# A change to a kernel

A Trainium2 kernel in raw Bass. Each change is traced through the code before it is run; then its result is given, and at the end why.

## The inputs

From the reference program:

~~~python
D_MODEL = 1024
BATCH = 1
SEQ = 512
DEPTH = 1
CHUNK = 64
Q_BLOCK = 128
SB_HEADS = 8
SB_HEAD_DIM = 64
SB_WIDTH = SB_HEADS * SB_HEAD_DIM
RET_HEADS = 4
RET_KEY_DIM = 128
RET_VALUE_DIM = 128
RET_QK_WIDTH = RET_HEADS * RET_KEY_DIM
RET_V_WIDTH = RET_HEADS * RET_VALUE_DIM
D_FF = 4 * D_MODEL
RMS_EPS = 1e-6
GN_EPS = 1e-5
ROPE_BASE = 10000.0
SPLIT_SIZES = (SB_WIDTH, SB_WIDTH, SB_WIDTH,
               RET_QK_WIDTH, RET_QK_WIDTH, RET_V_WIDTH, RET_V_WIDTH,
               D_MODEL, D_MODEL)
SPLIT_POINTS = tuple(int(p) for p in np.cumsum(SPLIT_SIZES)[:-1])
W_IN_COLS = int(sum(SPLIT_SIZES))
kernel_name = "sandwich_macaron_stickbreak_retention_hybrid"
_drawn_inputs = setup_inputs
def setup_inputs(seed: int = 0) -> dict:
    key = jax.random.key(seed)
    ks = jax.random.split(key, 20)
    def dense(k, fan_in, fan_out):
        return jax.random.normal(k, (DEPTH, fan_in, fan_out), jnp.float32) * fan_in ** -0.5
    def gain(k):
        return 1.0 + 0.02 * jax.random.normal(k, (DEPTH, D_MODEL), jnp.float32)
    return {
        "x": jax.random.normal(ks[0], (BATCH, SEQ, D_MODEL), jnp.float32),
        "g_ffn1_pre": gain(ks[1]),
        "g_ffn1_post": gain(ks[2]),
        "w_ffn1_gate": dense(ks[3], D_MODEL, D_FF),
        "w_ffn1_up": dense(ks[4], D_MODEL, D_FF),
        "w_ffn1_down": dense(ks[5], D_FF, D_MODEL),
        "g_mix_pre": gain(ks[6]),
        "w_in": dense(ks[7], D_MODEL, W_IN_COLS),
        "w_proj_sb": dense(ks[8], SB_WIDTH, D_MODEL),
        "w_proj_ret": dense(ks[9], RET_V_WIDTH, D_MODEL),
        "w_out": dense(ks[10], D_MODEL, D_MODEL),
        "g_mix_post": gain(ks[11]),
        "g_ffn2_pre": gain(ks[12]),
        "g_ffn2_post": gain(ks[13]),
        "w_ffn2_gate": dense(ks[14], D_MODEL, D_FF),
        "w_ffn2_up": dense(ks[15], D_MODEL, D_FF),
        "w_ffn2_down": dense(ks[16], D_FF, D_MODEL),
    }
def setup_inputs(seed=0):
    import zlib
    import numpy as np
    out = dict(_drawn_inputs(seed))
    spreads = {}
    factors = {'g_ffn1_pre': 2.904,
     'g_ffn1_post': 4.391,
     'g_mix_post': 11.022,
     'g_ffn2_pre': 19.849,
     'g_ffn2_post': 33.831}
    for name, (base, spread) in spreads.items():
        noise = np.random.default_rng([zlib.crc32(name.encode()), seed]).standard_normal(out[name].shape)
        drawn = base * np.exp(spread * noise) if base else spread * noise
        out[name] = __import__('jax').numpy.asarray(drawn.astype(out[name].dtype))
    for name, factor in factors.items():
        out[name] = (out[name] * factor).astype(out[name].dtype)
    return out
~~~

## The kernel

This version passes the check below. Parts that the changes do not touch are left out, as marked.

~~~python
from contextlib import ExitStack
import numpy as np
import concourse.bass as bass
from concourse import mybir
ALU = mybir.AluOpType
ACT = mybir.ActivationFunctionType
F32 = mybir.dt.float32
F32R = mybir.dt.float32r
P = 128
T = 512
D = 1024
KD = D // P
TT = T // P
# ... lines 14 to 20 left out
UNIT = KD * P
SLOTS = 4
AHEAD = 2
HALF = T // 2
KH = KD // 2
PRODUCTS = 7
NG = NF // 2
PE_ORDER = (1, 2, 6, 7, 5, 4, 3)
SPLIT_ORDER = (1, 2, 7, 6, 5, 4, 3)
DOWN_ORDER = (1, 7, 6, 4, 5, 2, 3)
DOWN_UNITS = 8
CHUNKS = 4
LEFT = 3
PLACE = {7: 0, 5: 1, 4: 2, 3: 3, 1: 4, 2: 5, 6: 6}
RAW11, RAW21, RAW12, RAW22 = range(4)
FIRST_SPLITS = ((RAW11, 0, UNIT), (RAW21, 0, UNIT // 2), (RAW21, UNIT // 2, UNIT // 2), (RAW12, 0, UNIT // 2),
                (RAW12, UNIT // 2, UNIT // 2), (RAW22, 0, UNIT // 2), (RAW22, UNIT // 2, UNIT // 2))
FIRST_FREE = {1: 5, 2: 5, 6: 6}
def made(p, m):
    return p * PRODUCTS + PE_ORDER.index(m) + 1
def splits(p, m):
    return p * PRODUCTS + SPLIT_ORDER.index(m) + 1
U_UP1 = 0
U_DOWN1 = U_UP1 + PRODUCTS * NG
U_V = U_DOWN1 + PRODUCTS * DOWN_UNITS
U_HEADS = U_V + 8
U_MERGE = U_HEADS + 5 * PAIRS
U_OUT = U_MERGE + 4 * KD
U_UP2 = U_OUT + KD
U_DOWN2 = U_UP2 + PRODUCTS * NG
# ... lines 51 to 57 stand in the diff
CONST_BYTES = 2080
LINE = 2048
def constants():
    p = np.arange(P)
# ... lines 62 to 117 left out
    events, at = fill[:lead], lead
# ... lines 119 to 127 left out
        at = upto
# ... lines 129 to 143 left out
def build(nc, x, gains, w_gate1, w_up1, w_down1, w_in, w_proj_sb, w_proj_ret, w_out,
          w_gate2, w_up2, w_down2, const, decay_t, rope_t, x_mid, out):
    with ExitStack() as ctx:
# ... lines 147 to 149 left out
        def place(name, shape, dt=F32, at=None):
            size = -(-int(np.prod(shape[1:])) * 4 // 32) * 32
            off = top[0] if at is None else at
            if at is None:
                top[0] += size
            assert off + size <= ARENA, (name, off + size)
            return nc.alloc_sbuf_tensor_at(name, shape, dt, offset=base + off), off + size
# ... lines 157 to 163 left out
        x_tok, _ = place("x_tok", [P, TT, D])
        h_at = top[0]
        h_hi, _ = place("h_hi", [P, KD, T], F32R)
        h_lo, _ = place("h_lo", [P, KD, T], F32R)
        w_raw, _ = place("w_raw", [P, SLOTS, UNIT])
# ... lines 169 to 177 left out
        act, ea = place("act", [P, 2, 2, NG, HALF], at=act_at)
# ... lines 179 to 183 left out
        assert e == h_at
        a1_hi, e = place("a1_hi", [P, KD, HALF], F32R, at=h_at)
# ... lines 186 to 192 left out
        s3_hi, e = place("s3_hi", [P, KH, HALF], F32R, at=ea)
# ... lines 194 to 197 left out
        m1_c, e = place("m1_c", [P, T], at=e1)
        u2_c, e = place("u2_c", [P, T], at=e)
        assert e <= small_at
# ... lines 201 to 208 stand in the diff
            l_lo.append(place(f"l_lo{i}", [P, CHUNKS, HALF], F32R, at=e + UNIT * 4)[0])
            e += 2 * UNIT * 4
        assert e <= act_at
        d_m1, e = place("d_m1", [P, 2, T], at=ea)
# ... lines 213 to 215 left out
        assert e <= small_at
# ... lines 217 to 220 left out
        b22_hi, e = place("b22_hi", [P, UNIT], F32R, at=e)
        a21_hi, e = place("a21_hi", [P, KH, HALF], F32R, at=act_at + quarter + 4096)
        b22_lo, e = place("b22_lo", [P, UNIT], F32R, at=act_at + quarter + 12288)
# ... lines 224 to 263 left out
        ps = ctx.enter_context(nc.psum_tensor("ps", [P, 8, T], F32))
        def sem(name):
            return ctx.enter_context(nc.semaphore(name))
        raw_full = [sem(f"raw_full{i}") for i in range(SLOTS)]
        w_hi_done, w_lo_done, unit_done = sem("w_hi_done"), sem("w_lo_done"), sem("unit_done")
        ident_in, const_in, tables_in = sem("ident_in"), sem("const_in"), sem("tables_in")
        x_in = [sem(f"x_in{t}") for t in range(TT)]
        g_in = [sem(f"g_in{i}") for i in range(6)]
        y_ready, y_squared, y_std, y_rstd, y_scaled, x_done = (
            sem("y_ready"), sem("y_squared"), sem("y_std"), sem("y_rstd"), sem("y_scaled"), sem("x_done"))
        x_squared, x_std, x_rstd, xn_done, xt_done, h_hi_done, h_lo_done = (
            sem("x_squared"), sem("x_std"), sem("x_rstd"), sem("xn_done"), sem("xt_done"), sem("h_hi_done"),
            sem("h_lo_done"))
        silu_done, a_done = sem("silu_done"), sem("a_done")
        f_sum, l_hi_done, l_lo_done = sem("f_sum"), sem("l_hi_done"), sem("l_lo_done")
        r_load = [sem(f"r_load{q}") for q in range(DOWN_UNITS)]
        r_full = [sem(f"r_full{q}") for q in range(DOWN_UNITS)]
# ... lines 281 to 288 stand in the diff
        t_done, copied, summed = sem("t_done"), sem("copied"), sem("summed")
        x_left = [sem("x_left0"), sem("x_left1")]
        v_ready, v_copied = sem("v_ready"), sem("v_copied")
        q_hi_done, q_lo_done, rope_mul, rope_done, g_copied = (
            sem("q_hi_done"), sem("q_lo_done"), sem("rope_mul"), sem("rope_done"), sem("g_copied"))
        z_ready, l_step, sp_raw, sp_ready, cum_done, s_done = (
            sem("z_ready"), sem("l_step"), sem("sp_raw"), sem("sp_ready"), sem("cum_done"), sem("s_done"))
# ... lines 296 to 302 stand in the diff
            sem("gn_copied"), sem("gn_squared"), sem("gn_var"), sem("gn_std"))
        gate_abs, gate_exp, gate_ln, gate_log, gate_scaled, gate_made = (
            sem("gate_abs"), sem("gate_exp"), sem("gate_ln"), sem("gate_log"), sem("gate_scaled"), sem("gate_made"))
        gn_v, or_hi_done, or_lo_done = sem("gn_v"), sem("or_hi_done"), sem("or_lo_done")
        sig_done, tm_done, m_done, m_hi_done, m_lo_done = (
            sem("sig_done"), sem("tm_done"), sem("m_done"), sem("m_hi_done"), sem("m_lo_done"))
        out_stored = sem("out_stored")
# ... lines 310 to 338 left out
        def unit_cols(u):
            return half_units(u - U_MERGE) if U_MERGE <= u < U_OUT else UNIT
        def bank_pair(t):
            return ps[:, 2 * t:2 * t + 2, :]
        def tok(t):
            return slice(t * P, (t + 1) * P)
# ... lines 345 to 352 left out
        def bank_cols(bank):
            return ps[:, bank, :].rearrange("p (f t) -> p f t", f=2)
        def left_of(m, c):
# ... lines 356 to 362 stand in the diff
            return ps[:, first:first + 3:2, :]
        N_T = 4 * (NG - 1)
        T_ORDER = (7, 6, 4, 5)
# ... lines 366 to 370 left out
        def _(sp_eng):
            def load(u, slot, src, cols=UNIT):
                sp_eng.wait_ge(w_lo_done, u - (SLOTS - 1))
                dst = w_raw[:, slot, 0:cols].rearrange("p (k c) -> p k c", k=src.shape[1])
                sp_eng.dma_start(dst, src).then_inc(raw_full[slot], 16)
# ... lines 376 to 381 left out
            def ffn_loads(fi, u0, wg, wu, wd, x_src):
# ... lines 383 to 387 left out
                def fetch(slot, src, used=None):
                    if used is not None:
                        sp_eng.wait_ge(*used)
                    dst = w_raw[:, slot, :].rearrange("p (k c) -> p k c", k=src.shape[1])
                    sp_eng.dma_start(dst, src).then_inc(raw_full[slot], 16)
# ... lines 393 to 397 left out
                for slot in range(SLOTS):
                    wait(sp_eng, w_lo_done, u0 - SLOTS + slot + 1)
# ... lines 400 to 402 left out
                if fi:
                    for t in range(TT):
                        sp_eng.wait_ge(x_done, TT + t + 1)
                        sp_eng.dma_start(x_mid[tok(t), :], x_tok[:, t, :]).then_inc(x_left[t // 2], 16)
# ... lines 407 to 410 left out
                def down_block(m, q):
                    j, d = m
                    return wd.rearrange("(g j p) c -> p g j c", j=2, p=P)[:, 2 * q:2 * q + 2, j, d * T:(d + 1) * T]
                def sum_load(m, q):
                    dst = d_sum[:, q, :].rearrange("p (g c) -> p g c", g=2)
                    sp_eng.dma_start(dst, down_block(m, q)).then_inc(r_load[q], 16)
                sp_eng.wait_ge(t_done, (fi + 1) * N_T)
                def m1_load(i):
                    dst = d_m1_raw[i][:, :].rearrange("p (g c) -> p g c", g=2)
                    sp_eng.dma_start(dst, down_block((0, 0), SLOTS + i)).then_inc(m1_in[i], 16)
                fetch(RAW11, down_block((0, 0), RAW11))
                fetch(RAW21, down_block((0, 0), RAW21))
                sp_eng.wait_ge(comb_done, 8 * fi + 8)
                m1_load(0)
                sp_eng.wait_ge(unit_done, ud - PRODUCTS + PE_ORDER.index(2) + 1)
                for q in range(4):
                    sum_load((0, 1), q)
                fetch(RAW12, down_block((0, 0), RAW12))
                fetch(RAW22, down_block((0, 0), RAW22), (w_lo_done, ud))
                sp_eng.wait_ge(unit_done, ud - PRODUCTS + PE_ORDER.index(7) + 1)
                m1_load(1)
                m1_load(2)
                sp_eng.wait_ge(unit_done, ud - PRODUCTS + PE_ORDER.index(5) + 1)
                sum_load((0, 1), 4)
                sum_load((0, 1), 5)
                sp_eng.wait_ge(unit_done, ud - PRODUCTS + PE_ORDER.index(4) + 1)
# ... lines 437 to 459 stand in the diff
                    fetch(q % SLOTS, down_block((1, q // DOWN_UNITS), q % DOWN_UNITS), (w_lo_done, u + q - SLOTS + 1))
            def first_tile(t):
                sp_eng.dma_start(x_tok[:, t, :], x[tok(t), :]).then_inc(x_in[t], 16)
# ... lines 463 to 466 left out
            u = U_V
# ... lines 468 to 472 left out
            sp_eng.wait_ge(unit_done, U_V)
            sp_eng.dma_start(decay[:, :, :], decay_t).then_inc(tables_in, 16)
            for t in range(TT):
                sp_eng.wait_ge(x_done, t + 1)
                sp_eng.dma_start(x_mid[tok(t), :], x_tok[:, t, :]).then_inc(x_spilled, 16)
            sp_eng.wait_ge(unit_done, U_V + 6)
# ... lines 479 to 487 left out
            sp_eng.wait_ge(x_spilled, 16 * TT)
            sp_eng.wait_ge(s_done, len(sb_tiles))
            sp_eng.wait_ge(gn_v, 2 * PAIRS)
            for t in range(TT):
                sp_eng.dma_start(x_tok[:, t, :], x_mid[tok(t), :]).then_inc(x_back, 16)
# ... lines 493 to 499 left out
            for t in range(TT - 1):
                sp_eng.wait_ge(x_done, 2 * TT + t + 1)
                sp_eng.dma_start(out[tok(t), :], x_tok[:, t, :]).then_inc(out_stored, 16)
            for half in range(2):
                sp_eng.wait_ge(x_done, 3 * TT + half)
                cs = slice(half * T, (half + 1) * T)
                sp_eng.dma_start(out[tok(TT - 1), cs], x_tok[:, TT - 1, cs]).then_inc(out_stored, 16)
            sp_eng.wait_ge(out_stored, 16 * (TT + 1))
        @block.tensor
        def _(pe):
            def evacuated(f):
                kind, p = FILLS[f]
                if kind in ("q", "k"):
                    pe.wait_ge(q_lo_done, 2 * p + "qk".index(kind) + 1)
# ... lines 514 to 607 left out
            def pair(fi, u0, p, par, second=False):
# ... lines 609 to 633 left out
                pe.wait_ge(w_lo_done, p * PRODUCTS + (n0 + 5))
# ... lines 635 to 638 left out
                pe.wait_ge(w_lo_done, p * PRODUCTS + (n0 + 6))
                pe.wait_ge(copied, p * 3 + (c0 + 3))
                product_of(4, B_DOWN)
                pe.wait_ge(w_lo_done, p * PRODUCTS + (n0 + 7))
# ... lines 643 to 656 left out
            def down_unit(fi, ud, u, tiles=(0, 1), last=False):
# ... lines 658 to 660 left out
                first = m in (1, 7, 6) and q == 0
                for g in range(2):
                    cols = slice(g * T, (g + 1) * T)
                    for tile in tiles:
                        o, at = ps[:, down_banks(m)[tile], :], slice(tile * P, (tile + 1) * P)
                        sh, sl = lh[:, 2 * (q % 2) + g, at], ll[:, 2 * (q % 2) + g, at]
                        pe.matmul(o, sh, wh[:, cols], start=first and g == 0, stop=False, skip_group_check=True)
# ... lines 668 to 670 left out
            def down(fi, u0, between):
                ud = u0 + PRODUCTS * NG
                for n in range(PRODUCTS * CHUNKS):
                    m = DOWN_ORDER[n // CHUNKS]
                    if n % CHUNKS == 0:
# ... lines 676 to 678 left out
                        elif m == 4:
                            pe.wait_ge(d_copied, 2 * fi + 2)
                        elif m == 5:
                            pe.wait_ge(d_summed, 4 * fi + 2)
# ... lines 683 to 689 stand in the diff
                            pe.wait_ge(w_lo_done, ud + u + 1)
                            down_unit(fi, ud, u, last=m in (3, 4) and u % DOWN_UNITS == DOWN_UNITS - 1
                                      ).then_inc(unit_done, 1)
                    else:
                        for tile in range(2):
                            for u in (2 * n, 2 * n + 1):
                                if tile == 0:
                                    pe.wait_ge(w_lo_done, ud + u + 1)
# ... lines 698 to 700 left out
                            if tile == 0:
                                mm.then_inc(y_half, 1)
# ... lines 703 to 719 left out
            def values_sb(t):
                pe.wait_ge(h_lo_done, TT + t + 1)
                for j in range(4):
                    u = U_V + j
                    if t == 0:
                        pe.wait_ge(w_lo_done, u + 1)
# ... lines 726 to 733 left out
            def values_r(j, tiles, last):
                u = U_V + 4 + j
                pe.wait_ge(w_lo_done, u + 1)
# ... lines 737 to 872 left out
            for k in range(KD - LAST):
                pe.wait_ge(w_lo_done, U_OUT + k + 1)
# ... lines 875 to 884 left out
            def last_out(t, halves=(0, 1)):
                if halves == (0, 1):
                    for k in range(KD - LAST, KD):
                        if t == 0:
                            pe.wait_ge(w_lo_done, U_OUT + k + 1)
# ... lines 890 to 914 left out
        def _(act_eng):
            act_eng.dma_start(cst[:, 0:MEAN], const[:, 0:MEAN]).then_inc(ident_in, 16)
            act_eng.preload_act_table_set("sqrt_and_others")
            def split(u, slot, turn, cols=UNIT):
                act_eng.wait_ge(raw_full[slot], turn * 16 + 16)
                wait(act_eng, unit_done, u - (SLOTS - 1))
                act_eng.activation(w_hi[slot][:, 0:cols], w_raw[:, slot, 0:cols], ACT.Copy).then_inc(w_hi_done, 1)
            def split_u(u):
                if u < U_END:
                    split(u, u % SLOTS, raw_turn(u), unit_cols(u))
            def y_spread(n, t, last_unit=None):
# ... lines 926 to 933 stand in the diff
                    act_eng.wait_ge(unit_done, last_unit + 1)
                first = n != 1 and t >= 2
                cs = slice(T if first else 0, D)
                act_eng.activation(JUNK[(1, 2, 1)[n]][:, cs], bank_pair(t).rearrange("p b c -> p (b c)")[:, cs], ACT.Square,
                                   accum_out=ssq[:, t:t + 1]).then_inc(y_squared, 1)
                if first:
                    act_eng.wait_ge(y_first, n + t - 1)
                act_eng.wait_ge(y_squared, TT * n + t + 1)
                act_eng.activation(std[:, t:t + 1], ssq[:, t:t + 1], ACT.Sqrt,
                                   bias=v_sum[:, 1, t:t + 1] if first else cst[:, EPS:EPS + 1], scale=1.0 / D
# ... lines 944 to 959 left out
            def stream_hi(n, t):
# ... lines 961 to 965 left out
                else:
                    act_eng.wait_ge(xn_done, TT * n + 2)
                    if n:
                        act_eng.wait_ge(x_left[0], 32)
                    act_eng.activation(a21_hi[:, :, tok(t - 2)], block_of(n, t, 0), ACT.Copy)
                    act_eng.activation(a22_hi[:, :, tok(t - 2)], block_of(n, t, 1), ACT.Copy).then_inc(h_hi_done, 1)
# ... lines 972 to 975 left out
            def head_hi():
                act_eng.wait_ge(raw_full[RAW11], 16)
# ... lines 978 to 987 left out
            def weights_hi(fi, u0, p, m):
                slot = PLACE[m]
# ... lines 990 to 994 left out
                else:
                    sum_made(fi, p, m)
                    act_eng.activation(w_hi[slot][:, :], w_sum[slot][:, :], ACT.Copy).then_inc(w_hi_done, 1)
            def return_wait(u0, p, m):
                if isinstance(p, int) and p == 1:
                    wait(act_eng, unit_done, u0 + FIRST_FREE.get(m, PLACE[m] + 1 - SLOTS))
                else:
                    act_eng.wait_ge(unit_done, p * PRODUCTS + (u0 + PE_ORDER.index(m) + 1 - PRODUCTS))
            def sum_made(fi, p, m):
                act_eng.wait_ge(t_done, p * 4 + (fi * N_T + T_ORDER.index(m) - 3))
            def first_hi(fi, u0, i):
# ... lines 1006 to 1008 left out
                act_eng.wait_ge(raw_full[raw], raw_turn(u0) * 16 + 16)
# ... lines 1010 to 1027 left out
            def keep_m7(fi, u0, p):
                act_eng.wait_ge(unit_done, p * PRODUCTS + (u0 + 4))
                if isinstance(p, int) and p == 1:
                    act_eng.wait_ge(comb_done, 8 * fi + 8)
                else:
                    act_eng.wait_ge(a_done, p * 2 + (NF * fi - 1))
                act_eng.activation(m7_c[:, :], ps[:, B_DOWN, :], ACT.Copy).then_inc(copied, 1)
# ... lines 1035 to 1038 left out
            def ffn(fi, u0, between):
                ud = u0 + PRODUCTS * NG
                c0 = N_SUMS * fi - 3
                def turn_of(p, par, last=False, first=False):
                    if first:
                        keep_m1(fi, u0, p, par)
                    weights_hi(fi, u0, p, 5)
                    weights_hi(fi, u0, p, 4)
                    if first:
                        keep_u2(fi, u0, p, par)
                    else:
# ... lines 1050 to 1055 stand in the diff
                        keep_u2(fi, u0, p, par)
                    if last:
# ... lines 1058 to 1064 stand in the diff
                        unit_hi(fi, ud, 1)
                    else:
                        weights_hi(fi, u0, p + 1, 7)
                        weights_hi(fi, u0, p + 1, 6)
# ... lines 1069 to 1079 left out
                turn_of(1, 1, first=True)
                with act_eng.Fori(1, NG // 2 - 1) as turn:
# ... lines 1082 to 1086 left out
                for n in range(1, PRODUCTS * CHUNKS):
# ... lines 1088 to 1096 left out
                    if n == 5:
                        act_eng.wait_ge(unit_done, ud + DOWN_UNITS)
                        act_eng.activation(d_m1[:, :, :], bank_two(4), ACT.Copy).then_inc(d_copied, 1)
                    if n == 9:
                        act_eng.wait_ge(unit_done, ud + 2 * DOWN_UNITS)
                        act_eng.activation(d_m7[:, :, :], bank_two(0), ACT.Copy).then_inc(d_copied, 1)
                    between(n)
            def chunk_hi(fi, ud, n):
                ph, c = divmod(n, CHUNKS)
                m = DOWN_ORDER[ph]
                act_eng.wait_ge(unit_done, ud + 2 * (n - LEFT) + 2 if n >= LEFT else ud - PRODUCTS + n + 1)
                if m == 1:
                    act_eng.wait_ge(a_done, NF * fi + 2 * CHUNKS * (c + 1))
                elif m in (7, 6, 5, 3):
                    act_eng.wait_ge(f_sum, 16 * fi + CHUNKS * (7, 6, 5, 3).index(m) + c + 1)
                act_eng.activation(l_hi[n % LEFT][:, :, :], left_of(m, c), ACT.Copy).then_inc(l_hi_done, 1)
            def unit_hi(fi, ud, u):
                ph, q = divmod(u, DOWN_UNITS)
                m = DOWN_ORDER[ph]
                act_eng.wait_ge(unit_done, ud + u - (SLOTS - 1))
                if m == 1 and q >= SLOTS:
# ... lines 1118 to 1124 stand in the diff
                    if m == 5:
                        act_eng.wait_ge(t1_made, DOWN_UNITS * fi + q + 1)
                        src = t1_at(q)
                    else:
                        act_eng.wait_ge(r_full[q], 48 * fi + 16 * ph)
                        src = d_sum[:, q, :]
                act_eng.activation(w_hi[u % SLOTS][:, :], src, ACT.Copy).then_inc(w_hi_done, 1)
            def negate(ud, q):
                act_eng.wait_ge(w_lo_done, ud + DOWN_ORDER.index(7) * DOWN_UNITS + q + 1)
                act_eng.activation(d_sum[:, q, :], d_sum[:, q, :], ACT.Copy, scale=-1.0).then_inc(r_neg, 1)
# ... lines 1135 to 1150 left out
            def first_channels(n):
                act_eng.wait_ge(unit_done, (U_V if n == 0 else U_END) - DOWN_UNITS)
# ... lines 1153 to 1175 left out
            def split_v(j):
                act_eng.wait_ge(raw_full[j % SLOTS], raw_turn(U_V + j) * 16 + 16)
# ... lines 1178 to 1339 left out
        def _(dve):
# ... lines 1341 to 1430 left out
            def weights_lo(fi, u0, p, m):
                slot = PLACE[m]
# ... lines 1433 to 1470 left out
            def sum_t4(fi, u0, p):
                dve.wait_ge(t_done, p * 4 + (fi * N_T - 2))
                free(u0, p, 4)
                dve.wait_ge(raw_full[RAW21], p * 16 + (raw_turn(u0) * 16 + 16))
                dve.tensor_tensor(w_sum[PLACE[4]][:, :], w_raw[:, RAW21, :],
                                  w_sum[PLACE[6]][:, :], ALU.subtract).then_inc(t_done, 1)
            def gate_first(u0, p, copies):
                dve.wait_ge(copied, copies)
                dve.wait_ge(unit_done, p * PRODUCTS + (u0 + PE_ORDER.index(2) + 1))
                dve.tensor_tensor(m1_c[:, :], m1_c[:, :], ps[:, B_M2, :], ALU.add).then_inc(summed, 1)
            def up_second(u0, p, par, copies):
                dve.wait_ge(copied, copies)
                dve.wait_ge(unit_done, p * PRODUCTS + (u0 + PE_ORDER.index(5) + 1))
                dve.tensor_tensor(m7_c[:, :], m7_c[:, :], ps[:, B_UP[par], :], ALU.add).then_inc(summed, 1)
            def gate_second(u0, p):
                dve.wait_ge(unit_done, p * PRODUCTS + (u0 + PE_ORDER.index(4) + 1))
                dve.tensor_tensor(u2_c[:, :], u2_c[:, :], ps[:, B_DOWN, :], ALU.add).then_inc(summed, 1)
# ... lines 1488 to 1492 left out
            def gated_first(u0, p, par, silus):
                a = act[:, :, 0, p, :]
                dve.wait_ge(silu_done, silus)
                dve.wait_ge(unit_done, p * PRODUCTS + (u0 + PE_ORDER.index(3) + 1))
# ... lines 1497 to 1502 left out
            def ffn(fi, u0, between):
                ud = u0 + PRODUCTS * NG
                c0, s0 = N_SUMS * fi - 3, 2 * NG * fi
                def turn_of(p, par, last=False, first=False):
# ... lines 1507 to 1509 left out
                    if first:
                        gate_first(u0, p, p * 3 + (c0 + 1))
                    weights_lo(fi, u0, p, 4)
                    if first:
# ... lines 1514 to 1521 left out
                    if last:
                        chunk_lo(fi, 0)
                        unit_lo(ud, 0)
# ... lines 1525 to 1535 stand in the diff
                        sum_t1(fi, u0, p + 1)
                    gated_second(p, p * 2 + (s0 + 2), p * 3 + (c0 + 2))
                    gated_first(u0, p, par, p * 2 + (s0 + 1))
# ... lines 1539 to 1551 left out
                turn_of(1, 1, first=True)
                with dve.Fori(1, NG // 2 - 1) as turn:
                    i = turn * 2
# ... lines 1555 to 1558 left out
                for n in range(PRODUCTS * CHUNKS):
# ... lines 1560 to 1562 left out
                        unit_lo(ud, 2 * n)
                        unit_lo(ud, 2 * n + 1)
                    if n < 3 * CHUNKS:
# ... lines 1566 to 1573 stand in the diff
                    if n == 13:
                        dve.wait_ge(unit_done, ud + 3 * DOWN_UNITS)
                        dve.tensor_tensor(d_u2[:, :, :], d_m1[:, :, :], bank_two(5), ALU.add).then_inc(d_summed, 1)
                    if n == 17:
                        dve.wait_ge(unit_done, ud + 4 * DOWN_UNITS)
                        dve.wait_ge(d_summed, 4 * fi + 2)
                        dve.tensor_tensor(bank_two(0), d_u2[:, :, :], bank_two(0), ALU.add).then_inc(d_summed, 1)
                    if n == 21:
                        dve.wait_ge(unit_done, ud + 5 * DOWN_UNITS)
# ... lines 1583 to 1588 stand in the diff
                dve.wait_ge(l_hi_done, PRODUCTS * CHUNKS * fi + n + 1)
                dve.tensor_tensor(l_lo[n % LEFT][:, :, :], left_of(DOWN_ORDER[ph], c),
                                  l_hi[n % LEFT][:, :, :].bitcast(F32), ALU.subtract).then_inc(l_lo_done, 1)
            def unit_lo(ud, u):
                ph, q = divmod(u, DOWN_UNITS)
                src = d_sum[:, q, :]
                if DOWN_ORDER[ph] == 1 and q >= SLOTS:
                    src = d_m1_raw[q - SLOTS][:, :]
                elif DOWN_ORDER[ph] in (1, 2, 3):
                    src = w_raw[:, q % SLOTS, :]
                elif DOWN_ORDER[ph] == 5:
                    src = t1_at(q)
                dve.wait_ge(w_hi_done, ud + u + 1)
# ... lines 1602 to 1617 stand in the diff
                split_before = PRODUCTS * CHUNKS * fi
                wait(dve, f_sum, 16 * fi + n + 1 - CHUNKS if step else 0)
                if step == 0:
                    dve.wait_ge(a_done, NF * fi + 2 * CHUNKS * (c + 1))
                    dve.tensor_tensor(a21, a21, a11, ALU.subtract).then_inc(f_sum, 1)
                elif step == 1:
                    dve.wait_ge(l_lo_done, split_before + CHUNKS + c + 1)
                    dve.tensor_tensor(a21, a21, a22, ALU.subtract).then_inc(f_sum, 1)
                elif step == 2:
                    dve.wait_ge(l_lo_done, split_before + c + 1)
                    dve.tensor_tensor(a11, a21, a11, ALU.add).then_inc(f_sum, 1)
# ... lines 1629 to 1644 stand in the diff
                    dve.wait_ge(g_in[G_PRE_MIX], 16)
                    into_stream(0, 1, G_POST1, 0.5)
                    normalise(1, 0, G_PRE_MIX)
                if n == 24:
                    normalise(1, 1, G_PRE_MIX)
                if n == 27:
                    stream_lo(1, 0)
                    stream_lo(1, 1)
                    first_half(0, 2, G_POST1)
# ... lines 1654 to 1660 stand in the diff
                    into_stream(2, 1, G_POST2, 0.5)
                if n == 27:
                    first_half(2, 2, G_POST2)
                    first_half(2, 3, G_POST2)
# ... lines 1665 to 1683 left out
            def split_v(j):
                dve.wait_ge(w_hi_done, U_V + j + 1)
                dve.tensor_tensor(w_lo[v_slot(j)][:, :], w_raw[:, j % SLOTS, :], w_hi[v_slot(j)][:, :].bitcast(F32),
# ... lines 1687 to 1696 stand in the diff
            into_stream(0, 3, G_POST1, 0.5)
            split_v(5)
            normalise(1, 3, G_PRE_MIX)
# ... lines 1700 to 1706 left out
            split_u(U_V + 6)
            split_u(U_V + 7)
            split_u(U_HEADS)
            split_u(U_HEADS + 1)
            def centre_v(t):
                if t < TT - 1:
                    dve.wait_ge(v_ready, TT - 1 + t + 1)
                else:
                    dve.wait_ge(unit_done, U_V + 8)
                vals = ps[:, 2 * t + 1, :].rearrange("p (h c) -> p h c", c=RD)
                dve.tensor_reduce(v_sum[:, t, :], vals, axis=mybir.AxisListType.X, op=ALU.add).then_inc(v_summed, 1)
                dve.wait_ge(v_summed, t + 1)
                dve.scalar_tensor_tensor(out=v_r[:, t, :].rearrange("p (h c) -> p h c", c=RD),
                                         in0=v_sum[:, t, :].unsqueeze(2).broadcast_to([P, RH, RD]), scalar=-1.0 / RD,
                                         in1=vals, op0=ALU.mult, op1=ALU.add).then_inc(v_centred, 1)
# ... lines 1722 to 1725 left out
            for ev in chain_first(events):
# ... lines 1727 to 1794 left out
                elif ev[0] == "gn_e":
# ... lines 1796 to 1798 left out
                    dve.scalar_tensor_tensor(out=gate, in0=g_r[:, :], scalar=0.0, in1=gate, op0=ALU.min,
                                             op1=ALU.subtract).then_inc(gate_log, 1)
# ... lines 1801 to 1804 left out
                    dve.scalar_tensor_tensor(out=gn_t[:, :], in0=gn_t[:, :], scalar=-0.5, in1=gate, op0=ALU.mult,
                                             op1=ALU.add).then_inc(gate_scaled, 1)
# ... lines 1807 to 1816 left out
            def merge(d, par, waits, first=0):
# ... lines 1818 to 1829 left out
                dve.tensor_tensor(tm[:, par, 0, :], tm[:, par, 0, :], tm[:, par, 1, :], ALU.add).then_inc(m_done, 1)
                dve.wait_ge(m_hi_done, d + 1)
                dve.tensor_tensor(m_lo[:, d, :], tm[:, par, 0, :], m_hi[:, d, :].bitcast(F32), ALU.subtract
                                  ).then_inc(m_lo_done, 1)
            merge(0, 0, False, first=2)
            merge(1, 1, False)
            with dve.Fori(1, KD // 2) as turn:
                d = turn * 2
                for par in range(2):
                    merge(d + par, par, True)
            for k in range(AHEAD, KD):
                split_u(U_OUT + k)
# ... lines 1842 to 1848 stand in the diff
            into_stream(1, 1, G_POST_MIX, 1.0)
            normalise(2, 1, G_PRE2)
            into_stream(1, 2, G_POST_MIX, 1.0)
# ... lines 1852 to 1855 left out
            normalise(2, 3, G_PRE2)
            stream_lo(2, 2)
            stream_lo(2, 3)
# ... lines 1859 to 1866 stand in the diff
        def _(pool):
            def weight_sums(fi, ud, wd):
# ... lines 1869 to 1875 stand in the diff
                            pool.wait_ge(w_lo_done, ud + DOWN_ORDER.index(6) * DOWN_UNITS + q + 1)
                        src = wd.rearrange("(g j p) c -> p g j c", j=2, p=P)[:, 2 * q:2 * q + 2, j, d * T:(d + 1) * T]
                        pool.dma_start(d_sum[:, q, :].rearrange("p (g c) -> p g c", g=2), src, accum_op=ALU.add
                                       ).then_inc(r_full[q], 16)
            weight_sums(0, U_DOWN1, w_down1)
            nl = nw = 0
            for ev in events:
                if ev[0] == "z" and ev[1][1] == 0:
# ... lines 1884 to 1889 left out
                    for hh in range(2 if b > 0 else 0):
                        pool.wait_ge(sp_ready, nl + hh + 1)
                        wait(pool, cum_lo_done, cum_count(nl + hh - 2))
                        first = cum[:, hh, (b - 1) * P:b * P]
                        if b == TT - 1:
                            pool.tensor_copy(first, sp[:, hh, 0:P]).then_inc(cum_done, 1)
                        else:
                            pool.tensor_copy(first, sp[:, hh, 0:P])
                            pool.tensor_tensor(cum[:, hh, b * P:T - P], cum[:, hh, b * P:T - P],
                                               sp[:, hh, P:T - b * P], ALU.add).then_inc(cum_done, 1)
# ... lines 1900 to 1930 left out
~~~

## The check

Each version is built for the chip and then run in the instruction-level simulator with its race detector on. The run must end, and the outputs must be finite and agree with the reference within bounds. A version can fail by a data race, a semaphore race, a deadlock, NaN or inf, wrong values, a read of memory that it has not written, or a refusal by the build. The simulator fills memory that was never written with NaN and refuses most reads of bytes that still belong to an earlier tile. The race detector takes semaphore waits and drains, with what follows from them, as order. Queue order serves between TensorE's matmuls and transposes, except in the row-tile case below; on another engine it does not order a compute instruction's write after an earlier compute instruction's read, whatever the distance. It also counts as data races, when nothing orders them, two engines on one PSUM bank and 32-partition quadrant, reads included; two matmuls from different row tiles of one tiling mode into one bank and quadrant; and two Pool instructions in which different Q7 cores both read or both write the same 16 partitions, the cores being counted from each operand's start partition. A wait on an engine's compute instruction covers its earlier compute instructions. Most reads of SBUF or PSUM bytes last written under another tensor's name are refused, padding included.

## Change 1, to the kernel above

~~~diff
--- before.py
+++ after.py
@@ -51,7 +51,7 @@
 U_END = U_DOWN2 + PRODUCTS * DOWN_UNITS
 def raw_turn(u):
     return (u // SLOTS - (PRODUCTS - SLOTS) * NG // SLOTS * ((u >= U_DOWN1) + (u >= U_DOWN2))
-            - 5 * ((u >= U_V) + (u >= U_END)))
+            - 9 * ((u >= U_V) + (u >= U_END)))
 C_QSB, C_KSB, C_VSB, C_QR, C_KR, C_VR, C_GR, C_GATE_SB, C_GATE_RET = 0, 4, 8, 12, 16, 20, 24, 28, 36
 IDENT, EPS, MEAN, NEG_TRI, NEG_ONES = 0, 128, 130, 258, 386
 CONST_COLS = 514
@@ -201,8 +201,8 @@
         d_sum, e = place("d_sum", [P, DOWN_UNITS, UNIT], at=h_at)
         d_m1_raw = [place(f"d_m1_raw{i}", [P, UNIT], at=at)[0] for i, at in
                     enumerate((ea + 3 * UNIT * 4, ea, ea + UNIT * 4, 0))]
-        d_t1, e = place("d_t1", [P, DOWN_UNITS // 2, UNIT], at=0)
-        assert e <= h_at
+        d_t1 = [place(f"d_t1_{q}", [P, UNIT], at=at)[0] for q, at in
+                ((4, ea + 3 * UNIT * 4), (5, 2 * UNIT * 4), (6, 3 * UNIT * 4), (7, ea + 4 * UNIT * 4))]
         l_hi, l_lo, e = [], [], mix_at
         for i in range(LEFT):
             l_hi.append(place(f"l_hi{i}", [P, CHUNKS, HALF], F32R, at=e)[0])
@@ -281,8 +281,8 @@
         y_squared_first, y_first = sem("y_squared_first"), sem("y_first")
         m1_in = [sem(f"m1_in{i}") for i in range(SLOTS)]
         t1_made = sem("t1_made")
-        r_neg, d_copied, d_summed, y_half, y_whole = (
-            sem("r_neg"), sem("d_copied"), sem("d_summed"), sem("y_half"), sem("y_whole"))
+        r_neg, d_copied, d_summed, y_half, m1_added = (
+            sem("r_neg"), sem("d_copied"), sem("d_summed"), sem("y_half"), sem("m1_added"))
         xn_first, xt_first, hi_first, lo_first, w_head_hi, w_head_lo = (
             sem("xn_first"), sem("xt_first"), sem("hi_first"), sem("lo_first"), sem("w_head_hi"), sem("w_head_lo"))
         a1_kept, comb_done, s_hi_done, s_lo_done = sem("a1_kept"), sem("comb_done"), sem("s_hi_done"), sem("s_lo_done")
@@ -296,7 +296,7 @@
         w_raw_done, w_masked, w_ret, o_done = sem("w_raw_done"), sem("w_masked"), sem("w_ret"), sem("o_done")
         osb_hi_done, osb_lo_done = sem("osb_hi_done"), sem("osb_lo_done")
         v_summed, v_centred = sem("v_summed"), sem("v_centred")
-        x_spilled, x_back, tri_done = sem("x_spilled"), sem("x_back"), sem("tri_done")
+        x_spilled, x_early, x_back, tri_done = sem("x_spilled"), sem("x_early"), sem("x_back"), sem("tri_done")
         sp_hi_done, sp_lo_done, cum_hi_done, cum_lo_done = (
             sem("sp_hi_done"), sem("sp_lo_done"), sem("cum_hi_done"), sem("cum_lo_done"))
         gn_copied, gn_squared, gn_var, gn_std = (
@@ -356,7 +356,9 @@
             j, half = {1: (0, 1), 7: (0, 0), 6: (0, 0), 4: (1, 0), 5: (0, 1), 2: (1, 1), 3: (0, 0)}[m]
             return act[:, j, half, c * CHUNKS:(c + 1) * CHUNKS, :]
         def t1_at(q):
-            return d_t1[:, q, :] if q < DOWN_UNITS // 2 else d_sum[:, q - DOWN_UNITS // 2, :]
+            return w_raw[:, q, :] if q < SLOTS else d_t1[q - SLOTS][:, :]
+        def b11_at(q):
+            return w_raw[:, q, :] if q < SLOTS else d_m1_raw[q - SLOTS][:, :]
         def down_banks(m):
             return {1: (4, 6), 2: (4, 6), 6: (5, 7), 5: (5, 7), 3: (5, 7), 7: (0, 2), 4: (0, 2)}[m]
         def bank_two(first):
@@ -437,23 +439,23 @@
                 m1_load(3)
                 sum_load((0, 1), 6)
                 sum_load((0, 1), 7)
-                for q in range(DOWN_UNITS):
-                    used = (w_lo_done, ud + 2 * DOWN_UNITS) if q < 2 else (t1_made, DOWN_UNITS * fi + q - 1)
-                    fetch(2 * (q % 2), down_block((0, 1), q), used)
-                    fetch(2 * (q % 2) + 1, down_block((0, 0), q))
-                for q in range(SLOTS):
-                    fetch(q, down_block((1, 0), q), (t1_made, DOWN_UNITS * fi + 7 + q // 2))
+                if fi:
+                    sp_eng.wait_ge(x_left[0], 32)
+                    sp_eng.wait_ge(x_left[1], 32)
+                sp_eng.wait_ge(t1_made, DOWN_UNITS * (fi + 1))
+                for t in (0, 1):
+                    sp_eng.dma_start(x_tok[:, t, :], x_src[tok(t), :]).then_inc(x_early, 16)
                 sp_eng.wait_ge(l_lo_done, (fi * PRODUCTS + DOWN_ORDER.index(4) + 1) * CHUNKS)
                 if fi == 0:
                     gain(G_POST1)
                     gain(G_PRE_MIX)
                 else:
                     gain(G_POST2)
-                sp_eng.wait_ge(w_lo_done, ud + DOWN_ORDER.index(5) * DOWN_UNITS + DOWN_UNITS // 2)
-                if fi:
-                    sp_eng.wait_ge(x_left[0], 32)
-                    sp_eng.wait_ge(x_left[1], 32)
-                for t in range(TT):
+                t1_used = ud + DOWN_ORDER.index(5) * DOWN_UNITS
+                for q in range(SLOTS):
+                    fetch(q, down_block((1, 0), q), (w_lo_done, t1_used + q + 1))
+                sp_eng.wait_ge(w_lo_done, t1_used + DOWN_UNITS - 1)
+                for t in (2, 3):
                     sp_eng.dma_start(x_tok[:, t, :], x_src[tok(t), :]).then_inc(x_back, 16)
                 u = ud + DOWN_ORDER.index(2) * DOWN_UNITS
                 for q in range(SLOTS, 2 * DOWN_UNITS):
@@ -683,7 +685,7 @@
                         elif m == 2:
                             pe.wait_ge(d_copied, 2 * fi + 1)
                         elif m == 3:
-                            pe.wait_ge(d_summed, 4 * fi + 4)
+                            pe.wait_ge(m1_added, fi + 1)
                     pe.wait_ge(l_lo_done, PRODUCTS * CHUNKS * fi + n + 1)
                     if n < PRODUCTS * CHUNKS - 1:
                         for u in (2 * n, 2 * n + 1):
@@ -926,8 +928,10 @@
                 if n != 1:
                     if t < 2:
                         act_eng.wait_ge(d_summed, 4 * (n // 2) + 4)
+                    elif t == 2:
+                        act_eng.wait_ge(y_half, n // 2 + 1)
                     else:
-                        act_eng.wait_ge(y_whole, 2 * (n // 2) + t - 1)
+                        act_eng.wait_ge(unit_done, U_V if n == 0 else U_END)
                 elif t < TT - 1:
                     act_eng.wait_ge(y_ready, t + 1)
                 else:
@@ -1050,6 +1054,8 @@
                         keep_m1(fi, u0, p, par)
                     weights_hi(fi, u0, p, 3)
                     silu(p, p * 3 + (c0 + 1), False)
+                    if first:
+                        keep_m7(fi, u0, p)
                     if not last:
                         weights_hi(fi, u0, p + 1, 1)
                     if not first:
@@ -1058,7 +1064,8 @@
                         chunk_hi(fi, ud, 0)
                     else:
                         weights_hi(fi, u0, p + 1, 2)
-                    keep_m7(fi, u0, p)
+                    if not first:
+                        keep_m7(fi, u0, p)
                     if last:
                         unit_hi(fi, ud, 0)
                         chunk_hi(fi, ud, 1)
@@ -1118,7 +1125,7 @@
                     act_eng.wait_ge(m1_in[q - SLOTS], 16 * fi + 16)
                     src = d_m1_raw[q - SLOTS][:, :]
                 elif m in (1, 2, 3):
-                    turn = raw_turn(ud) + {1: 0, 2: 5, 3: 7}[m] + q // SLOTS
+                    turn = raw_turn(ud) + {1: 0, 2: 1, 3: 3}[m] + q // SLOTS
                     act_eng.wait_ge(raw_full[q % SLOTS], turn * 16 + 16)
                     src = w_raw[:, q % SLOTS, :]
                 else:
@@ -1525,11 +1532,13 @@
                     up_second(u0, p, par, p * 3 + (c0 + 3))
                     if last:
                         unit_lo(ud, 1)
+                        sum_t1_down(fi, ud, 0)
                     else:
                         sum_t2(fi, u0, p + 1)
                     gate_second(u0, p)
                     if last:
                         chunk_lo(fi, 1)
+                        sum_t1_down(fi, ud, 1)
                     else:
                         weights_lo(fi, u0, p + 1, 7)
                         sum_t4(fi, u0, p + 1)
@@ -1566,8 +1575,9 @@
                         down_sum(fi, n)
                     elif 18 <= n < 18 + CHUNKS:
                         down_sum(fi, n - 18 + 3 * CHUNKS)
-                    if 11 <= n < 11 + DOWN_UNITS:
-                        sum_t1_down(fi, ud, n - 11)
+                    if 1 <= n < CHUNKS:
+                        sum_t1_down(fi, ud, 2 * n)
+                        sum_t1_down(fi, ud, 2 * n + 1)
                     if n == 9:
                         dve.wait_ge(d_copied, 2 * fi + 2)
                         dve.tensor_tensor(d_m7[:, :, :], d_m7[:, :, :], d_m1[:, :, :], ALU.add).then_inc(d_summed, 1)
@@ -1583,6 +1593,9 @@
                         dve.wait_ge(d_summed, 4 * fi + 3)
                         dve.tensor_tensor(ps[:, 1, :], d_m7[:, 0, :], ps[:, 5, :], ALU.add)
                         dve.tensor_tensor(ps[:, 3, :], d_m7[:, 1, :], ps[:, 7, :], ALU.add).then_inc(d_summed, 1)
+                        dve.wait_ge(d_copied, 2 * fi + 1)
+                        dve.tensor_tensor(ps[:, 5, :], d_m1[:, 0, :], ps[:, 5, :], ALU.add)
+                        dve.tensor_tensor(ps[:, 7, :], d_m1[:, 1, :], ps[:, 7, :], ALU.add).then_inc(m1_added, 1)
                     between(n)
             def chunk_lo(fi, n):
                 ph, c = divmod(n, CHUNKS)
@@ -1602,16 +1615,11 @@
                 dve.tensor_tensor(w_lo[u % SLOTS][:, :], src, w_hi[u % SLOTS][:, :].bitcast(F32), ALU.subtract
                                   ).then_inc(w_lo_done, 1)
             def sum_t1_down(fi, ud, q):
-                turn = raw_turn(ud) + 1 + q // 2
-                slot = 2 * (q % 2)
-                dve.wait_ge(raw_full[slot], turn * 16 + 16)
-                dve.wait_ge(raw_full[slot + 1], turn * 16 + 16)
-                if q < DOWN_UNITS // 2:
+                dve.wait_ge(r_load[q], 16 * fi + 16)
+                dve.wait_ge(w_lo_done, ud + q + 1)
+                if q in (5, 6):
                     dve.wait_ge(unit_done, ud)
-                else:
-                    dve.wait_ge(w_lo_done, ud + DOWN_ORDER.index(4) * DOWN_UNITS + q - DOWN_UNITS // 2 + 1)
-                dve.tensor_tensor(t1_at(q), w_raw[:, slot, :], w_raw[:, slot + 1, :], ALU.subtract
-                                  ).then_inc(t1_made, 1)
+                dve.tensor_tensor(t1_at(q), d_sum[:, q, :], b11_at(q), ALU.subtract).then_inc(t1_made, 1)
             def down_sum(fi, n):
                 step, c = divmod(n, CHUNKS)
                 a21, a11, a22, a12 = left_of(7, c), left_of(1, c), left_of(4, c), left_of(2, c)
@@ -1629,16 +1637,9 @@
                 else:
                     dve.wait_ge(l_lo_done, split_before + 2 * CHUNKS + c + 1)
                     dve.tensor_tensor(a21, a12, a21, ALU.add).then_inc(f_sum, 1)
-            def last_sum(fi, ud, tile):
-                if tile == 0:
-                    dve.wait_ge(y_half, fi + 1)
-                else:
-                    dve.wait_ge(unit_done, ud + PRODUCTS * DOWN_UNITS)
-                b = ps[:, down_banks(3)[tile], :]
-                dve.tensor_tensor(b, d_m1[:, tile, :], b, ALU.add).then_inc(y_whole, 1)
             def first_norms(n):
                 if n == 22:
-                    dve.wait_ge(x_back, 16 * TT)
+                    dve.wait_ge(x_early, 32)
                     dve.wait_ge(g_in[G_POST1], 16)
                     into_stream(0, 0, G_POST1, 0.5)
                 if n == 23:
@@ -1654,7 +1655,7 @@
                     first_half(0, 3, G_POST1)
             def first_outputs(n):
                 if n == 22:
-                    dve.wait_ge(x_back, 16 * 3 * TT)
+                    dve.wait_ge(x_early, 64)
                     dve.wait_ge(g_in[G_POST2], 16)
                     into_stream(2, 0, G_POST2, 0.5)
                 if n == 23:
@@ -1687,10 +1688,9 @@
                                   ALU.subtract).then_inc(w_lo_done, 1)
             split_u(U_V)
             split_u(U_V + 1)
-            last_sum(0, U_DOWN1, 0)
             split_u(U_V + 2)
-            last_sum(0, U_DOWN1, 1)
             split_u(U_V + 3)
+            dve.wait_ge(x_back, 32)
             into_stream(0, 2, G_POST1, 0.5)
             split_v(4)
             normalise(1, 2, G_PRE_MIX)
@@ -1842,7 +1842,7 @@
             for i in range(PRODUCTS):
                 first_lo(U_UP2, i)
             dve.wait_ge(g_in[G_POST_MIX], 16)
-            dve.wait_ge(x_back, 16 * 2 * TT)
+            dve.wait_ge(x_back, 32 + 16 * TT)
             into_stream(1, 0, G_POST_MIX, 1.0)
             dve.wait_ge(g_in[G_PRE2], 16)
             normalise(2, 0, G_PRE2)
@@ -1859,8 +1859,7 @@
             stream_sums(2, 2)
             stream_sums(2, 3)
             ffn(1, U_UP2, first_outputs)
-            last_sum(1, U_DOWN2, 0)
-            last_sum(1, U_DOWN2, 1)
+            dve.wait_ge(x_back, 64 + 16 * TT)
             into_stream(2, 2, G_POST2, 0.5)
             into_stream(2, 3, G_POST2, 0.5, halves=2)
         @block.gpsimd
@@ -1869,7 +1868,7 @@
                 for step, (j, d) in enumerate(((1, 1), (0, 0), (1, 0))):
                     for q in range(DOWN_UNITS):
                         if step == 0:
-                            pool.wait_ge(r_load[q], 16 * fi + 16)
+                            pool.wait_ge(t1_made, DOWN_UNITS * fi + q + 1)
                         elif step == 1:
                             pool.wait_ge(r_neg, DOWN_UNITS * fi + q + 1)
                         else:
~~~

### Trace

1. The hunks in order.
 - `raw_turn`: the offset per FFN goes from 5 to 9.
 - `d_t1` (one tensor at arena 0, 4 units) becomes four tensors: q=4 at ea+12288, q=5 at 8192, q=6 at 12288, q=7 at ea+16384.
 - Semaphores: `y_whole` removed, `m1_added` and `x_early` added.
 - `t1_at` now gives w_raw slots for q<4, and `b11_at` is new.
 - SP: eight pairs of fetches removed, x tiles 0 and 1 loaded on `x_early`, (1,0) fetched after the m=5 splits, tiles 2 and 3 on `x_back`.
 - PE: m=3 waits on `m1_added`.
 - ACT: waits in `y_spread`, `keep_m7` moved in the first turn, turn offsets in `unit_hi`.
 - DVE: `sum_t1_down` earlier and from `d_sum`, new adds into banks 5 and 7, `last_sum` removed, `x_back` counts.
 - Pool: step 0 waits on `t1_made`.

2. raw_turn counts. UNIT is 1024 floats, 4096 bytes, and SLOTS is 4. Old down fetches per slot: 1 for m=1 (RAW11..RAW22), 16 in the T1 loop over 4 slots = 4, one of (1,0) for q<4, then `range(SLOTS, 2*DOWN_UNITS)` = 12, or 3. Total 1+4+1+3 = 9. New total: 1+1+3 = 5. Down units are 56, which the formula u//SLOTS counts as 14 per slot. Old: 14-5 = 9, matches. New: 14-9 = 5, matches. `unit_hi`: m=1 turn 0, m=2 q<4 turn 1, q 4..7 turn 2, m=3 turns 3 and 4. Closed by {1: 0, 2: 1, 3: 3}.

3. T1 values. The old T1 was (0,1) minus (0,0). Now d_sum[q], loaded by `sum_load((0, 1), q)`, minus `b11_at(q)`, which is w_raw[q] for q<4, filled by RAW11, RAW21, RAW12, RAW22 = 0,1,2,3 with down_block((0,0), slot), and d_m1_raw[q-4] for 4..7, filled by m1_load. Value same. Pool then accumulates (1,1) into d_sum, so it must follow the read: `pool.wait_ge(t1_made, DOWN_UNITS * fi + q + 1)`. DVE waits r_load[q]; this carries the load to Pool. Good.

4. In-place writes. For q<4, t1_at(q) is w_raw[:, q, :], both input and output. Readers of w_raw q: the ACT split and the DVE `unit_lo` of m=1 unit q; `dve.wait_ge(w_lo_done, ud + q + 1)` covers the latter, which itself waited on w_hi_done ud+u+1. For q=4, d_t1 at ea+3*UNIT*4 = ea+12288 is d_m1_raw[0]'s place. q=7 at ea+16384 is a place of its own; d_m1_raw[3] is at 0. q=5 sits at 8192, q=6 at 12288. d_m1_raw: 0 at ea+12288, 1 at ea, 2 at ea+4096, 3 at 0. The write of q=4 is in place over d_m1_raw[0], under another name, as a same-address elementwise operation: it reads the old name and writes the new one.

5. Does anything else use these places? `d_m1` is [P,2,T] at ea: 4096 bytes, ea..ea+4096, on d_m1_raw[1]. It is written by ACT at n==5 after unit_done ud+8. Now d_m1_raw[1] is read by sum_t1_down q=5 on DVE. When is q=5 issued? n=1: q=2,3; n=2: q=4,5; n=3: q=6,7. ACT's d_m1 copy waits `unit_done, ud + DOWN_UNITS` = all eight m=1 units multiplied. Is the DVE read of q=5 ordered before it? PE's unit 7 waits w_lo_done ud+8, made by DVE at n=3, since `unit_lo(ud, 2*n)` and 2n+1 at n=3 are units 6 and 7. q=5's instruction is issued at n=2, before unit_lo 6 and 7 on DVE. A wait on an engine's compute instruction covers its earlier compute instructions, so w_lo_done covers q=5. The next places, lines 213 to 215 for d_m7 and d_u2, presumably follow d_m1 at ea+4096, ea+8192, each 4096 bytes. d_m7 at ea+4096 would cover d_m1_raw[2], read by q=6, which is issued at n=3 after unit_lo 7.

6. Order of d_m7's write against q=6: ACT writes d_m7 at n==9 after `unit_done, ud + 2 * DOWN_UNITS`, so units of m=7 are split on DVE after q=6. Closed. d_u2 at ea+8192 ends at ea+12288, which abuts q=4 at ea+12288. The offset 3*UNIT*4 fits three such tensors; their lines are left out, but d_m1_raw[0] at the same place already coexisted only up to m=1, so the question stays: d_u2 is written at n==13, while q=4's T1 is read in the m=5 phase, n=16..19. With sizes of 4096 each and a chain from ea there is no overlap.

7. Tail of d_t1[7]: ea+16384..ea+20480, versus `small_at`. m1_c and u2_c and s3_hi live at ea in the pair phase. s3_hi [P,KH,HALF] is 4 KiB at ea; m1_c at e1, u2_c after, `assert e <= small_at`. Are these free when q=7 writes? m1_c, u2_c (2048 bytes each) and m7_c are used by DVE in the last turn; q=7 comes at n=3, after the last gated operations on DVE, and their writers on ACT were awaited through `copied`. ACT reads of them: silu reads m1_c and u2_c, followed by silu_done awaited in `gated_first` and `gated_second`. For q=4 and d_m1_raw[0] at ea+12288, m1_load(0) after comb_done already lands before the last turn ends, and m1_load(1), (2) after PE 7. Thus that region holds none of the pair copies past the loads' times. q=7's place at ea+16384 may hold one (m1_c, u2_c), all consumed by DVE before n=3 on the last turn; `unit_lo` chains through waits, but the same-engine write-after-read is not ordered by the queue. DVE reads u2_c in `gate_second`, ahead of `gated_second`, which increments a_done; `chunk_hi` waits `a_done, NF*fi+2*CHUNKS*(c+1)`; for c=3 that is 2*16 = 32 = NF, all a_done. q=7 waits w_lo_done ud+8 and r_load; earlier at n=3, chunk_lo(3) waited l_hi_done for chunk 3, and down_sum step 0 waits a_done 32. At n=3, down_sum(3) precedes the sums in the body and itself waits `a_done, ... 2*CHUNKS*4`. Closed.

8. q=5 and q=6 at 8192 and 12288. Arena 0 up is x_tok (16 KiB, then h_at): x_tok is [P,4,1024], 4096 bytes per tile, so 16384 bytes total; q=5 is tile 2, q=6 is tile 3, and d_m1_raw[3] is tile 0. In the pair phase this region holds s tensors for the pairs; the guard is `dve.wait_ge(unit_done, ud)` for q in (5,6), as formerly for q<4 of the old tensor at 0. For fi=1, x_tok is spilled to x_mid through x_left; the old T1 writes waited only unit_done too. The reading DMAs end before pair-phase reuse. Closed.

9. x loads. Tiles 0 and 1 load after `t1_made, DOWN_UNITS*(fi+1)`, so d_m1_raw[3] at tile 0 has been read by q=7, and by its split. Tile 1 (4096..8192) was pair-phase memory: t1_made 8 follows q=6's unit_done ud, so the PE operands are free. ACT and DVE writers there are ordered through PE. Tiles 2 and 3 wait `w_lo_done, t1_used + DOWN_UNITS - 1` = seven splits, units 0..6 of m=5, covering q=5 and q=6. ACT's read precedes via w_hi_done. Closed.

10. w_raw slots. T1 q<4 lives in w_raw[q] until m=5; SP's (1,0) fetch waits t1_used+q+1. Is w_raw otherwise written? `sp_eng` order has no other. The m=5 split happens at n about 16..; fetch then arrives for m=2 at n=20. `unit_hi` for m=5 waits t1_made. Other slot users: the loop at q from SLOTS has `(w_lo_done, u + q - SLOTS + 1)`, unchanged. Closed.

11. Deadlock check. SP: previously gains waited after the fetches; now t1_made 8 (n=3) then l_lo_done for m=4 (n=15), then w_lo of m=5 from n=16. DVE at n=22 waits x_early, issued long before. r_load order: q 4,5 load after unit 5, q 6,7 after unit 4 of the last pair. In the last turn DVE issues sum_t1_down(0) after unit_lo(1), before gate_second. It waits r_load[0], issued by SP after `comb_done` and m=2 unit: SP fetch order m1_load(0), then sum_loads 0..3, then RAW12, RAW22. Slot 0 and 1 fetched before. q=0 needs r_load[0] only after unit m=2 (second of the last pair). d_sum at h_at overlaps a-operands; its readiness guard unchanged. q=1 after chunk_lo(1) needs r_load[1], same wait. No cycle: neither awaits anything after gate_second.
 At n=1, q=2,3: w_lo_done ud+4, made by unit_lo 2, 3 in the same n. w_raw slots 2,3 hold RAW12, RAW22; the latter's fetch waits w_lo_done ud, satisfied. n=2: q=4,5 need unit 4,5 splits. q=5 waits unit_done ud: PE's last pair. Fine.

12. q=0,1 order against `unit_lo`: sum_t1_down(0) overwrites w_raw[0] after w_lo_done ud+1 from unit_lo(0); q=1 after ud+2, from unit_lo(1). Does any remaining pair-phase work read w_raw 0 or 1? `sum_t4` and its kin precede, since these slots were already refetched.
 `negate` reads and writes d_sum[q] on ACT, after w_lo m=7, which follows Pool's step 0 through r_full. The m=7 split waits `r_full[q], 48*fi+16*ph` with ph=1: 16. Closed.

13. `keep_m7` in the first turn is moved before weights_hi(p+1, 1). For first, p=1, order on ACT was silu, weights_hi(2,1), keep_u2 no, weights_hi(2,2), keep_m7. Its waits: unit_done 7+u0+4 and comb_done. PE's unit at PE_ORDER index 3 (m=7). comb_done comes from DVE or ACT's stream work of pair 0; silu does not depend on later splits. Copied counts: keep_m1, keep_u2, keep_m7 per pair stay in order 1,2,3, as keep_u2 is before. DVE's `up_second` awaits p*3+c0+3. Does comb_done 8 depend on an ACT instruction now behind keep_m7? SP awaited comb_done 8 for m1_load(0) and PE's product order for pair 0's combinations is before pair 1 on DVE; ACT's next steps are splits of pair 2, which no combination of pair 0 needs. Plausible and closed unless line 1069 to 1079 hold such work; those run before turn_of.

14. The m1 add into banks 5 and 7. M3's bank is pre-seeded: bank = d_m1 + M5 stuff, then m=3 accumulates. `first = m in (1, 7, 6)` for start=True; m=6,5,3 share banks (5,7), with m=5 and m=3 accumulating on m=6's bits. At n==21 DVE waits unit_done ud+40, i.e. phases 1,7,6,4,5 done, reads ps 5, 7 after d_summed 3, writes 1, 3, then adds d_m1 to ps 5 and 7. Bits are set by m=6's start, so m=3 accumulates onto DVE-written data; the Trainium skill says VectorE writes neither set nor clear bits and accumulation lands on the written data where the bit is set. Formerly m=3 accumulated onto the same bank and d_m1 was added afterwards: sum equal. d_summed at n=21 is value 4, for the outputs in 1, 3.

15. Bank conflicts: PE at n=20..23 runs m=2 on (4,6); DVE touches 5, 7, 1, 3. m=3 at n=24 waits `m1_added, fi + 1`. Was m=3 also ordered by d_summed 4? m1_added is later on DVE and covers it. DVE read of ps5 followed by a DVE write to ps5: the read for ps[:,1] has no semaphore wait between it and the in-place write of ps5. The detector states that outside TensorE queue order "does not order a write after an earlier read, whatever the distance". The line between is `dve.wait_ge(d_copied, 2 * fi + 1)`, met by ACT long before (n=5) and not by this read. The first add reads ps[:, 5, :] and increments nothing; the second reads ps[:, 7, :] and increments d_summed to 4*fi+4, on which DVE does not wait. So is the write to ps[:, 5, :] ordered after the read? No semaphore orders it: a same-engine write-after-read hazard, on both fi.

16. Could similar pairs exist in passing code? `dve.wait_ge(d_summed, 4 * fi + 3)` at n==21 and 4*fi+2 at n==17 show the passing code waits between dependent DVE operations. In `sum_t1_down`, each in-place write waits w_lo_done. In `down_sum`, a21 is written after reads with f_sum and l_lo_done waits. The gating of `merge` waits on m_hi_done. These lines keep the rule throughout; only the new adds lack a d_summed 4*fi+4 wait.

17. Other waits: `y_spread` t==2 waits y_half, t==3 unit_done U_V or U_END. These match the final m=3 tiles. x_back counts: 32 per FFN, 16*TT mid: 32, 96, 128 = 64+16*TT. Right. In `y_spread`, y_half is ACT's wait for tile 0 of the final bank; `into_stream(0, 2)` on DVE presumably follows y_squared. Closed.

18. Weighing. Counts, fetches, T1 placement and PSUM accumulation close. What remains is at n==21: the read of banks 5 and 7 followed by DVE's write of the same banks, with only `d_copied` awaited between. It is present on every schedule and comes with the first FFN. The forecast is a data race on PSUM bank 5 between two Vector instructions.

Verdict before the run: it fails with a data race (chance of passing: 14 in 100).

### Result

The version passed the check. It also gave the right result on a Trainium2 chip.

## Why change 1 passed

A near version failed with a data race:

~~~text
RaceCondition: Single-core race (core 0)
READ(d_m1_raw3_105) without proper synchronization with prior op WRITE(x_tok_55) that updates x_early to 16, but this READ only waited on x_early >= 0. The prior op is SDMA packets on HWDGE queue of SP (qSPDynamicHW) engines 0,1,2,3,4,5,6,7,8,9,10,11,12,13,14,15 (#85 on engine 0).
Prior Instruction I-227 :  SP DMACopy wait:S[w_lo_done]>=120 out=[dt.float32@x_tok_55_set:[[4096, 128], [1, 1024]]] in=[dt.float32@x_set:[[1024, 128], [1, 1024]]] queue=qSPDynamicHW mode=Copy oob_is_err=True cce_op=AluOpType.bypass single_packet=False ant_dge_precooked=True  update:S[x_early]+=16
[cut]
~~~

From that version to this one:

~~~diff
--- before.py
+++ after.py
@@ -443,5 +443,5 @@
                     sp_eng.wait_ge(x_left[0], 32)
                     sp_eng.wait_ge(x_left[1], 32)
-                sp_eng.wait_ge(w_lo_done, ud + DOWN_UNITS)
+                sp_eng.wait_ge(t1_made, DOWN_UNITS * (fi + 1))
                 for t in (0, 1):
                     sp_eng.dma_start(x_tok[:, t, :], x_src[tok(t), :]).then_inc(x_early, 16)
~~~

The tightest place is x_tok tile 0. `d_m1_raw[3]` lies at arena 0, inside that tile, and besides the two reads of its split (`unit_hi` on ACT, `unit_lo` on DVE) it now has a further reader: `sum_t1_down` with q=7 reads it through `b11_at(7)`. At n=3 the DVE issues `unit_lo(ud, 7)` first and `sum_t1_down(fi, ud, 7)` later. The split alone therefore does not show that the last read is over. `sp_eng.wait_ge(t1_made, DOWN_UNITS * (fi + 1))` does, because q=7 makes the eighth increment.

The near version waited on `w_lo_done, ud + DOWN_UNITS`. With ud = 112 in the first FFN that is 120, the value in the message. Its write of x_tok and read of d_m1_raw3 are this pair. That one wait is all that differs.

The rule, from the check and the message, is that a wait on an engine's compute instruction covers that instruction and its earlier compute instructions, not the later T1 read.

The other risks close. Five fetches per slot match 14 - 9. Pool waits for `t1_made` before accumulating into d_sum. `m1_added` orders the DVE adds into banks 5 and 7 before m=3. The Trainium skill states that a matmul without `first_mm` accumulates onto engine-written data where the bit is set, and m=6 and m=5 have set those bits.

The trace in hindsight. Step 15 went wrong. It took the read in `dve.tensor_tensor(ps[:, 1, :], d_m7[:, 0, :], ps[:, 5, :], ALU.add)` and the later write in `dve.tensor_tensor(ps[:, 5, :], d_m1[:, 0, :], ps[:, 5, :], ALU.add)` as a certain race. No printed wait orders that pair, yet the run reports none, so the stated write-after-read rule was carried too far here. Likely the writer's own read of the same bytes supersedes the older one in the detector; no printed message shows this. The form was printed: the writer is an in-place add over exactly the range read before. The skill's account of a strict-FIFO VectorE weighed at most against harm on the chip, since the check does not take queue order on VectorE as order.

Step 16 offered weak support: the waits at n==17 and n==21 follow DVE results that are read or come before in the `d_summed` chain, and do not show a need to guard this pair.

Step 9 closed the real risk with the right line. The counts in steps 2, 10 and 17 hold on recount.

To carry over. When a change adds a second reader to a staging buffer that a DMA later overwrites, check that the DMA waits on that reader's own increment or on one that covers it, such as a later compute instruction's on its engine, not on an earlier instruction's. An in-place add over exactly the range that the same VectorE has just read is weak ground for a confident race forecast.
